# A change to a kernel

A Trainium2 kernel in raw Bass. Each change is traced through the code before it is run; then its result is given, and at the end why.

## The inputs

From the reference program:

~~~python
D_MODEL = 1024
BATCH = 1
SEQ = 512
DEPTH = 2
DEC_BATCH = 8
DEC_SEQ = 4
PAST_LEN = 2048
PAGE_SIZE = 128
H_A = 4
DK_A = 64
DV_A = 128
GATE_RANK = 16
GATE_TAU = 16.0
CHUNK = 64
H_B = 8
P_B = 64
N_B = 64
G_B = 2
CONV_W = 4
D_B = H_B * P_B
CONV_DIM = D_B + 2 * G_B * N_B
POOL_WINDOWS = (2, 4, 8, 16)
POOL_GROUP = 128
D_C = len(POOL_WINDOWS) * POOL_GROUP
POOL_BUF = max(POOL_WINDOWS) - 1
H_D = 8
HD_D = 64
D_D = H_D * HD_D
MOBA_BLOCK = 256
MOBA_TOPK = 3
MOBA_QBLOCK = 32
ROT_DIM = HD_D // 4
ROPE_THETA = 500000.0
N_GROUPS = 4
EXP_PER_GROUP = 8
TOP_FINE = 2
D_EXPERT = 256
D_AB_OUT = H_A * DV_A + D_B
D_CD_OUT = D_C + D_D
DN_ALPHA = (2 * DEPTH) ** 0.25
DN_BETA = (8 * DEPTH) ** -0.25
LN_EPS = 1e-5
RMS_EPS = 1e-6
kernel_name = 'hybrid_gla_ssd_pool_moba_hmoe_step'
~~~

The reference program's inputs, by name, type and shape:

~~~text
x_prompt: float32 [1, 512, 1024]
x_sample: float32 [8, 4, 1024]
state_gla: float32 [8, 4, 64, 128]
state_ssm: float32 [8, 8, 64, 64]
state_conv: float32 [8, 3, 768]
state_pool: float32 [8, 15, 512]
cache_k: float32 [160, 128, 8, 64]
cache_v: float32 [160, 128, 8, 64]
page_table: int32 [8, 16]
ab_w_in: float32 [1024, 2840]
ab_w_gate2: float32 [16, 256]
ab_b_gate: float32 [256]
ab_gla_norm: float32 [128]
ab_conv_w: float32 [4, 768]
ab_conv_b: float32 [768]
ab_dt_bias: float32 [8]
ab_a_log: float32 [8]
ab_d_skip: float32 [8]
ab_ssm_norm: float32 [512]
ab_w_out: float32 [1024, 1024]
cd_w_in: float32 [1024, 2048]
cd_w_pool: float32 [4, 128, 128]
cd_pool_scale: float32 [512]
cd_w_out: float32 [1024, 1024]
moe_w_coarse: float32 [2, 1024, 4]
moe_b_coarse: float32 [2, 4]
moe_w_fine: float32 [2, 4, 1024, 8]
moe_b_fine: float32 [2, 4, 8]
moe_w_gate_up: float32 [2, 4, 8, 1024, 512]
moe_w_down: float32 [2, 4, 8, 256, 1024]
ln_g: float32 [2, 2, 1024]
ln_b: float32 [2, 2, 1024]
~~~

## The kernel

This version passes the check below. Parts that the changes do not touch are left out, as marked.

~~~python
from contextlib import ExitStack
import numpy as np
import concourse.bass as bass
from concourse import mybir
F32 = mybir.dt.float32
I32 = mybir.dt.int32
ALU = mybir.AluOpType
ACT = mybir.ActivationFunctionType
AX = mybir.AxisListType
D = 1024
KD = D // 128
SEQ, NB, NS = 512, 8, 4
NTOK = SEQ + NB * NS
TILES = [(t, 128) for t in range(4)] + [(4, NB * NS)]
ORDER = TILES[4:] + TILES[:4]
# ... lines 16 to 23 left out
NPAIR = (NE + (2 * NTOK - NE) // SLOT + 1) // 2
NTILE = 2 * NPAIR
ROWS = 640
FAR = 8192.0
# ... lines 28 to 35 left out
def constants():
    p = np.arange(128)
    j, i = p[:, None], p[None, :]
    parts = {}
    parts["ident"] = np.eye(128)
    for name, c in (("p", 64), ("s", NS)):
        same = j // c == i // c
        used = 128 if name == "p" else NB * NS
        parts["tri_" + name] = (same & (j <= i))[:, 0:used]
        parts["suf_" + name] = (same & (j > i))[:, 0:used]
    parts["sum4"] = p[:, None] % 32 == np.arange(32)[None, :]
    parts["bfree"] = np.broadcast_to((np.arange(32)[None, :] // NS == np.arange(NB)[:, None]).reshape(1, NB * 32), (128, NB * 32))
    parts["ones"] = np.ones((128, 128))
    parts["before"] = j < i
    parts["causal"] = np.where(i <= j, 0.0, NEG)
    parts["cmask"] = p[:, None] // 64 == np.arange(2)
    parts["bmask"] = p[:, None] // NS == np.arange(NB)
    parts["lt8"] = np.broadcast_to((np.arange(8)[:, None] > np.arange(8)[None, :]).reshape(1, 64), (128, 64))
    cnt = np.zeros((4, 16))
    for g, w in enumerate(WINDOWS):
        cnt[g, :PBUF] = 1.0 / np.minimum(w, np.arange(PBUF) + 1)
    parts["invcnt"] = np.broadcast_to(cnt.reshape(1, 64), (128, 64))
    parts["pidx"] = p[:, None]
    parts["p32"] = p[:, None] % 32
    parts["iota"] = np.broadcast_to(places()[None, :], (128, 128))
    parts["first"] = np.broadcast_to(places()[None, 0:64] + 1, (128, 64))
    parts["m128"] = np.broadcast_to(128 * np.arange(NPAIR + 1)[None, :], (128, NPAIR + 1))
    tok = p[:, None] + 128 * np.arange(5)
    parts["valid"] = tok < NTOK
    dest = np.concatenate([tok, tok + ROWS], axis=1)
    parts["dest"] = np.where(np.tile(tok < NTOK, 2), dest - FAR, 0)
    parts["m64"] = np.broadcast_to(SLOT * np.arange(1, 9)[None, :], (128, 8))
    parts["e64"] = np.broadcast_to(SLOT * np.arange(NE)[None, :], (128, NE))
    parts["tile"] = np.broadcast_to(np.arange(NTILE - NE)[None, :], (128, NTILE - NE))
    parts["ownneg"] = np.where(np.arange(NS)[None, :] <= p[:, None] % NS, 0.0, NEG)
    for g in range(2):
        parts[f"ownb{g}"] = p[:, None] // 32 + 4 * g == np.arange(NB)[None, :]
    parts["hmask"] = (p[:, None] // NS) % 8 == np.arange(8)
    parts["sumh"] = ((p[:, None] // 32) * NS + p[:, None] % NS) == np.arange(16)[None, :]
# ... lines 75 to 79 left out
    parts["rope"] = rope.reshape(5, 128, 16).transpose(1, 0, 2).reshape(128, 80)
    at, cols, out = 0, {}, []
    for name, a in parts.items():
        a = np.asarray(a, np.float32).reshape(128, -1)
        cols[name] = (at, at + a.shape[1])
        at += a.shape[1]
        out.append(a)
    return np.ascontiguousarray(np.concatenate(out, axis=1)), cols
class Count:
    def __init__(self, eng, sem):
        self.eng, self.sem, self.n = eng, sem, 0
    def add(self, ins):
        ins.then_inc(self.sem, 1)
        self.n += 1
    def wait(self):
        self.eng.wait_ge(self.sem, self.n)
# ... lines 96 to 98 left out
class Scope(ExitStack):
# ... lines 100 to 103 left out
    def sb(self, name, shape, dt=F32):
        return self.enter_context(self.nc.sbuf_tensor(f"{self.name}_{name}", shape, dt))
    def ps(self, name, cols=512):
        return self.enter_context(self.nc.psum_tensor(f"{self.name}_psum_{name}", [128, cols], F32))
    def sem(self, name):
        if f"{self.name}_{name}" in self.kept:
            return self.kept[f"{self.name}_{name}"]
        sem = self.enter_context(self.nc.semaphore(f"{self.name}_{name}"))
        self.used.append(sem.num)
        return sem
# ... lines 114 to 129 left out
    for _ in range(n):
        nc.tensor.matmul(out[:, 0:256], C("ident"), C("ones").unsqueeze(1).to_broadcast([128, 2, 128]), start=True, stop=True)
def sum_in_quarters(nc, out, N, lhsT, rhs):
    w = N // 4
    for k in range(KD):
        for q in range(4):
            last = nc.tensor.matmul(out[32 * q:32 * q + 32, 0:w], lhsT(k), rhs(k)[:, q * w:(q + 1) * w],
                                    start=(k == 0), stop=(k == KD - 1), tile_position=(0, 32 * q))
    return last
def combine_rows(E):
    return [w[:, 0:2 * D].rearrange("p (k n) -> p k n", k=2) for w in E.wg[0:4] + E.wd[0:1]]
def load_rows(sp, y, y_dram, y_in, tiles):
    for t, P in tiles:
        for k in range(2):
# ... lines 144 to 182 stand in the diff
            for a, (dst, out_sem) in enumerate(((g, g_out), (b, b_out))):
                for h in range(2):
                    last = nc.tensor.matmul(dst[:, 512 * h:512 * h + 512], C("ones")[0:1, :], lines[a][h],
                                            start=True, stop=True)
                last.then_inc(out_sem, 1)
        @block.vector
        def _(dve):
# ... lines 190 to 201 stand in the diff
                c.step(V.bn_aggr(mv[:P, t, :], st[:P, t, :, :].rearrange("p a b -> p (a b)")))
                V.tensor_scalar(rstd[:P, t:t + 1], mv[:P, t, 1:2], HALVED_EPS, None, ALU.add).then_inc(var_in, 1)
            def measured(i):
                t, P = ORDER[i]
                dve.wait_ge(spread, i - 1)
                V.tensor_scalar(rstd[:P, t:t + 1], mv[:P, t, 1:2], HALVED_EPS, None, ALU.add).then_inc(var_in, 1)
                c.step(V.tensor_scalar(mv[:P, t, 0:1], below[:P, t:t + 1], -32.0, None, ALU.mult))
            def centre(i):
                t, P = ORDER[i]
                if i == 0:
                    dve.wait_ge(g_out, 1)
                c.step(V.scalar_tensor_tensor(out=X[:P, t, :], in0=y[t][:P, 0, :], scalar=mv[:P, t, 0:1], in1=g[:P, :],
                                              op0=ALU.subtract, op1=ALU.mult))
# ... lines 215 to 224 stand in the diff
            measure(0)
            centre(0)
            measure(1)
            finish(0)
            centre(1)
            finish(1)
            for i in range(2, 5):
# ... lines 232 to 242 stand in the diff
                nc.scalar.activation(unread[:P, :], y[t][:P, 0, :], ACT.Square, bias=below[:P, t:t + 1], scale=1 / 32,
                                     accum_out=mv[:P, t, 1:2]).then_inc(spread, 1)
            def take_root(i):
# ... lines 246 to 256 stand in the diff
        self.cw = s.sb("cw", [128, 6, 5])
        self.wgd = s.sb("wgd", [128, KD, 32])
        self.wg2 = s.sb("wg2", [128, 264])
        self.bg = s.sb("bg", [128, 264])
        self.heads = s.sb("heads", [128, 16])
        self.norms = s.sb("norms", [128, 640])
        self.small = [(self.cw[:, :, :], A["conv_taps_T"]),
                      (self.convst[:, :, :], A["conv_state_T"]),
                      (self.wg2[:, :], A["w_gate2_dt"]),
                      (self.bg[:, 0:256], A["ab_b_gate"].partition_broadcast(128)),
                      (self.bg[:, 256:264], A["ab_dt_bias"].partition_broadcast(128)),
                      (self.heads[:, 0:8], A["ab_a_log"].partition_broadcast(128)),
                      (self.heads[:, 8:16], A["ab_d_skip"].partition_broadcast(128))]
        self.late = [(self.norms[:, 0:128], A["ab_gla_norm"].partition_broadcast(128)),
                     (self.norms[:, 128:640], A["ab_ssm_norm"].partition_broadcast(128))]
def mixer_ab(nc, A, C, consts, X, xT, pages, kpages, row, wide, back, ahead):
    HALF = NTOK // 2
    with Scope(nc, "ab") as s:
        w = [x[:, :].rearrange("p (k n) -> p k n", k=KD) for x in wide] + [s.sb("w2", [128, KD, 512])]
        I = MixerInputs(A, s)
# ... lines 277 to 313 left out
        (summed, by_act, by_dve, dv, ac, gd_in, small_in, const_in, table_in, state_in, norm_in, heads_exp, convolved,
         ends_in, log_in, soft_in, silu_x) = (s.sem(x) for x in (
             "summed", "by_act", "by_dve", "dve_steps", "act_steps", "gates_in", "small_in", "consts_in", "table_in",
             "states_in", "norms_in", "heads_exp", "convolved", "ends_ready", "log_ready", "soft_ready", "silu_x"))
        (based, rowed, crossed, sums_out, exps, later_in, decayed, carried, wexp, weighed, att, masked, upd, states, outs, y_out, o_out,
         o_sq, gated, y_sq, root, final, zmask, old_used, added, new_g, new_s) = (s.sem(x) for x in (
             "based", "rowed", "crossed", "sums_out", "exps", "later_in", "decayed", "carried", "wexp", "weighed", "att", "masked",
             "updated", "states", "outs", "y_out", "o_out", "o_squared", "gated", "y_squared", "root", "final",
             "zmask", "old_used", "added", "new_g", "new_s"))
        spread_k, spread_b = s.sem("spread_k"), s.sem("spread_b")
        quarter = [slice(32 * n, 32 * n + 32) for n in range(4)]
        STARTS = (0, 1, 2, 4, 6, KD)
        start_in = [s.sem(f"start_in{j}") for j in range(5)]
        w_in = [s.sem(f"w_in{i}") for i in range(3)]
        late, stored = s.kept["late_loaded"], s.kept["ab_stored"]
# ... lines 329 to 339 left out
        NO = {n: i for i, n in enumerate(NAMES)}
# ... lines 341 to 348 left out
        def tile(i):
            t, P = TILES[SEQNO[i]]
            return t, P, slice(tok0(t), tok0(t) + P)
        block = s.block()
        @block.sync
        def _(sp):
# ... lines 355 to 357 left out
            for j, (a, b) in enumerate(zip(STARTS, STARTS[1:])):
# ... lines 359 to 362 left out
            for dst, src in I.small:
                sp.dma_start(dst, src).then_inc(small_in, 16)
# ... lines 365 to 373 left out
            sp.dma_start(ptab[:, :], A["page_table"].rearrange("b n -> (b n)").partition_broadcast(128))\
              .then_inc(table_in, 16)
            sp.dma_start(row[:, :], A["page_table"].rearrange("b n -> (b n)").unsqueeze(0)).then_inc(late, 16)
            for dst, src in I.late:
                sp.dma_start(dst, src).then_inc(norm_in, 16)
# ... lines 379 to 381 left out
            sp.dma_start(A["conv_T"], ends[:, :, :]).then_inc(stored, 16)
            sp.wait_ge(new_g, 1)
            sp.dma_start(A["gla_sT"], G0[:, :, :, :]).then_inc(stored, 16)
            sp.wait_ge(new_s, 1)
            sp.dma_start(A["ssm_sT"], S0[:, :, :]).then_inc(stored, 16)
            ready(sp, "rS")
            sp.dma_start(X[0:32, 4, :], back(4)).then_inc(x_in[4], 16)
            sp.wait_ge(stored, 16 * 3)
            for t in range(4):
                sp.dma_start(X[:, t, :], back(t)).then_inc(x_in[t], 16)
            for h, n in enumerate(("v3", "z3")):
# ... lines 393 to 396 left out
            sp.dma_start(A["gla_pT"], Sg[:, 2, :]).then_inc(stored, 16)
            sp.dma_start(A["ssm_pT"], Ss[:, 2, :]).then_inc(stored, 16)
            sp.wait_ge(late, 16)
            sp.wait_ge(stored, 16 * 5)
        @block.tensor
        def _(pe):
# ... lines 403 to 414 left out
            def opening():
                gates = [begin(f"g{h}") for h in range(2)]
                firsts = [(begin(f"x{f}{h}"), f, slice(HALF * h, HALF * h + HALF)) for f in range(2) for h in range(2)]
# ... lines 418 to 506 left out
            def rows(i):
# ... lines 508 to 512 left out
                if t < 4:
                    mm(pr0[:, :], C("suf_p"), later[:, 0:4, :].rearrange("p a b -> p (a b)"), start=True, stop=True).then_inc(rowed, 1)
                    for g in range(2):
                        for c in range(2):
                            chunk = slice(tok0(t) + 64 * c, tok0(t) + 64 * c + 64)
# ... lines 518 to 527 left out
            def attend(i):
# ... lines 529 to 532 left out
                for h in range(4):
                    for r in ((slice(0, 64), slice(64, 128)) if t < 4 else (slice(0, P),)):
# ... lines 535 to 537 left out
            def update(i):
# ... lines 539 to 543 left out
                two = [(slice(64 * c, 64 * c + 64), (pa, pb)[c]) for c in range(2)]
# ... lines 545 to 554 left out
            def outputs(i):
# ... lines 556 to 564 left out
                if t < 4:
                    for h in range(8):
                        for c in range(2):
                            r = slice(64 * c, 64 * c + 64)
# ... lines 569 to 587 left out
                two = [(c, slice(64 * c, 64 * c + 64), (2 * t + c) % 3) for c in range(2)]
# ... lines 589 to 597 left out
            def new_gla():
# ... lines 599 to 601 left out
                for b in range(4):
                    for hh in range(2):
                        for n, out in enumerate((pa, pb, px, pc)):
# ... lines 605 to 610 left out
            def new_ssm():
                pe.wait_ge(spread_b, 7)
                pe.wait_ge(new_g, 1)
                for b in range(2):
                    for g in range(2):
                        for n, out in enumerate((pr0, pr1, px, pc)):
# ... lines 617 to 621 left out
            def flip(i):
                t, P, tk = tile(i)
                pe.wait_ge(final, i + 1)
# ... lines 625 to 695 left out
        def _(act):
            go, c = nc.scalar.activation, Count(act, ac)
            def half_of(n, dst, scale=1.0):
                ready(act, n)
                go(dst, bank(n)[:, 0:HALF], ACT.Copy, scale=scale).then_inc(by_act, 1)
            def activate(f):
# ... lines 702 to 704 left out
                else:
                    for g in range(2):
                        r = slice(64 * g, 64 * g + 64)
                        go(Cz[r, g, :], xbcC[r, 5, :], ACT.Silu).then_inc(silu_x, 1)
            def logs():
                copied(act, "L4")
                c.step(go(soft[:, :, :], logit[:, :, :], ACT.Abs))
                c.step(go(soft[:, :, :], soft[:, :, :], ACT.Exp, scale=-1.0))
                go(soft[:, :, :], soft[:, :, :], ACT.Ln, bias=1.0).then_inc(log_in, 1)
            def silu_rows(n, dst, after=None):
# ... lines 715 to 718 left out
                go(dst[:, :], bank(n)[:P, :], ACT.Silu).then_inc(by_act, 1)
# ... lines 720 to 754 left out
            def turned(i):
                t, P, tk = tile(i)
                ready(act, f"f{t}0")
                go(xT[:, 0:4, tk], bank(f"f{t}0")[:, :4 * P].rearrange("p (c n) -> p c n", c=4), ACT.Copy).then_inc(by_act, 1)
# ... lines 759 to 817 left out
        def _(dve):
            c, V = Count(dve, dv), nc.vector
            def rest_of(n, dst, sample, scale=1.0):
# ... lines 821 to 826 left out
                V.tensor_scalar(sample, last, scale, None, ALU.mult).then_inc(by_dve, 1)
# ... lines 828 to 842 left out
            def copy(n, dst):
                ready(dve, n)
                P = dst.shape[0]
                V.tensor_copy(dst[:, :], bank(n)[:P, :]).then_inc(by_dve, 1)
# ... lines 847 to 960 left out
            def settle(i):
# ... lines 962 to 975 left out
                V.scalar_tensor_tensor(out=y, in0=y, scalar=ms[:P, t, 4:5], in1=I.norms[:P, 128:640],
                                       op0=ALU.mult, op1=ALU.mult).then_inc(final, 1)
# ... lines 978 to 1113 left out
class Experts:
    RING = 7
    def __init__(self, nc, A, M, l, X, wide):
# ... lines 1117 to 1124 left out
        self.wd = [M.sb(f"wd{i}", [128, 2 * D]) for i in range(self.RING - 1)] + [X[:, 2:4, :].rearrange("p t n -> p (t n)")]
        self.w_out = [w[:, :].rearrange("p (k n) -> p k n", k=KD) for w in self.wg[-2:]]
        self.up_in = [[M.sem(f"up{h}_in{i}") for i in range(4)] for h in range(2)]
        self.down_in = [M.sem(f"down_in{i}") for i in range(4)]
# ... lines 1129 to 1144 left out
    def load_down(self, eng, n):
        row = (self.l * NE + n) * 128
        eng.dma_start(self.wd[n % self.RING][:, :], self.w_dn[row:row + 128, :]).then_inc(self.down_in[n // 2 % 4], 16)
# ... lines 1148 to 1156 left out
    def load_down_part(self, eng, n, half, landed):
        row = (self.l * NE + n) * 128
        cols = slice(512 * half, 512 * half + 512)
        eng.dma_start(self.wd[n % self.RING][:, :].rearrange("p (j d) -> p j d", j=2)[:, :, cols],
                      self.w_dn[row:row + 128, :].rearrange("p (j d) -> p j d", j=2)[:, :, cols]).then_inc(landed, 16)
# ... lines 1162 to 1174 left out
def settle_parts(nc, s, place, C, X, lng, lnb, ln_T, mixT, w_dram, l, w_router, b_router, lg, xT, rows, E, back, done, ahead, first, old=None):
# ... lines 1176 to 1178 left out
    rstd, nmr = place("rstd", [128, 5]), place("nmr", [128, 5])
# ... lines 1180 to 1211 left out
    (gb_in, router_in, summed, added, dv, var_in, root, mean_in, normed, final, T_in, T_out, logits, logit_c,
     assigned, ranked, counted, positioned, placed, tiled, ex_in, ex_out, onehots, destined, shared, toks, told, blank, stored, scaled, prepared, prepared_c) = (s.sem(x) for x in (
# ... lines 1214 to 1217 left out
    w_in = [s.sem(f"w_in{h}") for h in range(2)]
    x_in = [s.sem(f"x_in{i}") for i in range(5)]
    hot, tables, picked, rows_out = (s.sem(x) for x in ("hot", "tables", "picked", "rows_out"))
    xt, x0, sl, hr = first.turned, first.x0, first.sl, first.hr
    def sync(sp):
        def router():
            sp.dma_start(wr[:, :, :], w_router[l]).then_inc(router_in, 16)
            sp.dma_start(gbT[:, :, :], ln_T).then_inc(router_in, 16)
            sp.dma_start(br[:, :], b_router[l].partition_broadcast(128)).then_inc(router_in, 16)
# ... lines 1227 to 1230 left out
        sp.dma_start(gb[:, 0, :], lng.partition_broadcast(128)).then_inc(gb_in, 16)
        sp.dma_start(gb[:, 1, :], lnb.partition_broadcast(128)).then_inc(gb_in, 16)
        E.fill(sp)
        for i, (t, P) in enumerate(ORDER):
# ... lines 1235 to 1238 left out
            sp.wait_ge(final, 2 * i + 2)
            sp.dma_start(rows[tok0(t):tok0(t) + P, :], X[:P, t, :]).then_inc(stored, 16)
        E.load_down(sp, 5)
        sp.wait_ge(stored, 16 * 5)
        sp.wait_ge(picked, 2)
        E.load_down(sp, 6)
    def gpsimd(pool):
        nc.gpsimd.memset(E.xg[1][:, :], 0.0).then_inc(blank, 1)
        pool.wait_ge(told, 1)
        pool.wait_ge(stored, 16 * 5)
# ... lines 1249 to 1251 left out
    def tensor(pe):
# ... lines 1253 to 1268 left out
        def prepare():
            pe.wait_ge(scaled, 1)
# ... lines 1271 to 1298 left out
            last = nc.tensor.matmul(pr[:, 32 * i:32 * i + 32], C("before"), mine,
                                    start=(i == 0), stop=(i == 4), skip_group_check=True)
# ... lines 1301 to 1310 left out
        def pick(i, halves=(0, 1)):
            t, P = ORDER[i]
            pe.wait_ge(hot, i + 1)
            for h in halves:
                pe.wait_ge(final, 2 * i + h + 1)
# ... lines 1316 to 1366 left out
        nc.tensor.matmul(pm[0][:, 0:32], tilesT[:, 0:1].to_broadcast([32, 128]), C("before")[0:32, 0:32],
                         start=True, stop=True)
# ... lines 1369 to 1384 left out
    def vector(dve):
        c, V = Count(dve, dv), nc.vector
# ... lines 1387 to 1411 left out
        def spread_begin(i):
# ... lines 1413 to 1417 left out
            V.tensor_scalar(rstd[:P, t:t + 1], mv[:P, t, 1:2], LN_EPS, None, ALU.add).then_inc(var_in, 1)
# ... lines 1419 to 1434 left out
        def affine(i, halves=(0, 1)):
# ... lines 1436 to 1438 left out
            for h in halves:
# ... lines 1440 to 1442 left out
                V.tensor_tensor(x, x, gb[:P, 1, 512 * h:512 * h + 512], ALU.add).then_inc(final, 1)
# ... lines 1444 to 1497 left out
        def router_tables():
# ... lines 1499 to 1502 left out
            V.tensor_reduce(wrb[:, 36:72], wr[:, :, :].rearrange("p k n -> p n k"), AX.X, ALU.add).then_inc(scaled, 1)
# ... lines 1504 to 1564 left out
        c.add(V.scalar_tensor_tensor(out=rr[:, 1, :], in0=rr[:, 0, :], scalar=-128.0, in1=pos[:, :],
                                     op0=ALU.mult, op1=ALU.add))
# ... lines 1567 to 1604 left out
    def scalar(act):
        for i, (t, P) in enumerate(ORDER):
            for h in range(2):
                act.wait_ge(T_in, 2 * i + h + 1)
                nc.scalar.activation(xT[:, 4 * h:4 * h + 4, tok0(t):tok0(t) + P],
                                     pt[h][:, :4 * P].rearrange("p (c n) -> p c n", c=4), ACT.Copy).then_inc(T_out, 1)
            act.wait_ge(var_in, i + 1)
            nc.scalar.activation(rstd[:P, t:t + 1], rstd[:P, t:t + 1], ACT.Sqrt).then_inc(root, 1)
# ... lines 1613 to 1617 left out
        for h in range(2):
            act.wait_ge(picked, h + 1)
            nc.scalar.activation(E.xg[0][:, 512 * h:512 * h + 512], pp[1 + h][:, :], ACT.Copy).then_inc(rows_out, 1)
# ... lines 1621 to 1629 left out
def expert_parts(nc, s, C, X, E, xT, xd, yd, first, px, py, unread, Y, y, y_in, lines, line_in, query):
# ... lines 1631 to 1633 left out
    parts = ((main, main + 1), (main + 1, NPAIR))
    wg, wd = E.wg, E.wd
# ... lines 1636 to 1639 left out
    wx = [s.sem(f"extra_weights{i}") for i in range(2)]
    wxd = [s.sem(f"extra_down{i}") for i in range(2)]
    wx_second, down_second = s.sem("extra_second_half"), s.sem("last_down_second_half")
    xl = [s.sem(f"rows{i}") for i in range(4)]
    ys = [s.sem(f"kept{i}") for i in range(2)]
    all_landed = s.sem("all_landed")
    xt, gh, gu, sl, hr = first.turned, first.gh, first.gu, first.sl, first.hr
    xta, xtd, ht, htc, dh, dn, yc = (s.sem(x) for x in ("x_act", "x_dve", "h_T", "h_copied", "down_half", "down", "y_copied"))
# ... lines 1648 to 1708 left out
    def sync(sp):
# ... lines 1710 to 1726 left out
        if lines:
            sp.dma_start(X[0:1, 4, :], lines[0].partition_broadcast(1)).then_inc(line_in, 16)
# ... lines 1729 to 1820 left out
    def copy_x(i, half, eng, sem):
# ... lines 1822 to 1824 left out
        dst, src = xgT[i % 2][:, 4 * half:4 * half + 4, :], px[half][:, :].rearrange("p (j n) -> p j n", j=4)
        ins = nc.scalar.activation(dst, src, ACT.Copy) if half == 0 else nc.vector.tensor_copy(dst, src)
        ins.then_inc(sem, 1)
    def copy_y(i, dve):
        if i >= 2:
            dve.wait_ge(ys[i % 2], 16 * (i // 2))
        for half, done in enumerate((dh, dn)):
            dve.wait_ge(done, i + 1)
# ... lines 1833 to 1836 left out
    def scalar(act):
        def copy_h(i):
# ... lines 1839 to 1841 left out
            nc.scalar.activation(hT, ph[:, 0:256].rearrange("p (j n) -> p j n", j=2), ACT.Copy).then_inc(htc, 1)
# ... lines 1843 to 1896 left out
class FirstPair:
    def __init__(self, nc, se, C, E, xT, pg, ph):
        self.nc, self.C, self.E, self.xT, self.pg, self.ph = nc, C, E, xT, pg, ph
        self.turned, self.x0, self.gh, self.gu, self.sl, self.hr = (se.sem(x) for x in (
# ... lines 1901 to 1938 left out
        (sync1, pool1, pe1, dve1, act1), px, py, unread = settle_parts(nc, s, place, C, X, lng, lnb, ln_T, mixT, w_dram, l, w_router,
                                                               b_router, lg, xT, xd, E, back, done, ahead, first, old)
# ... lines 1941 to 1995 left out
def mixer_cd(nc, A, C, X, xT, pages, kpages, table, wide, jb, y, y_dram, kept, old):
    mixT = xT
    scale = 64 ** -0.5
    flat = X[:, :, :].rearrange("p t n -> p (t n)")
    S = [flat[:, 2048 * G:2048 * G + 2048] for G in range(2)]
    Q = flat[:, 4096:5120].rearrange("p (b c n) -> p b c n", b=NB, c=4)
    with Scope(nc, "cd") as s:
# ... lines 2003 to 2005 left out
        rstd, nmr = s.sb("rstd", [128, 5]), s.sb("nmr", [128, 5])
# ... lines 2007 to 2015 left out
        pscale = s.sb("scale", [128, 4])
# ... lines 2017 to 2029 left out
        P = [s.sb(f"P{i}", [128, 2, 512]) for i in range(2)] + [S[1][:, 0:1024].rearrange("p (h n) -> p h n", h=2)]
# ... lines 2031 to 2035 left out
        (first_paired, paired, gb_in, var_in, root, mean_in, normed, T_in, T_act, T_dve) = (s.sem(x) for x in (
            "first_paired", "paired", "gb_in", "var_in", "root", "mean_in", "normed", "T_in", "T_act", "T_dve"))
        y_in = [s.kept[f"n01_y_in{i}"] for i in range(5)]
        rows_stored, sample_stored, rest_stored = s.kept["n01_rows_stored"], s.sem("sample_stored"), s.sem("rest_stored")
        line_in, restored = s.sem("line_in"), s.sem("restored")
        gamma, beta = (vt[:, :, :].rearrange("p t n -> p (t n)")[:, D * a:D * a + D] for a in range(2))
        w_in = [s.sem(f"w_in{i}") for i in range(2)]
        k_in, g_in, v_in = ([s.kept[f"cd_{n}{i}"] for i in range(2)] for n in ("k_in", "g_in", "v_in"))
        small_in, kv_stored, pool_stored = s.sem("small_in"), s.kept["cd_kv_stored"], s.kept["cd_pool_stored"]
        (jobs, evicted, rotated, turned, turned_c, q_built, scored, scored_c, soft_in, exps, own_r, own_T, own_c,
         PT_s, PT_c, v_used, summed, O_w, O_T, O_c, windowed, ended, dv) = (s.sem(x) for x in (
# ... lines 2047 to 2049 left out
        (p_scored, p_max, p_exp, p_normed, p_T, p_Tc, p_out, p_outc) = (s.sem(x) for x in (
# ... lines 2051 to 2074 left out
        def _(sp):
# ... lines 2076 to 2079 left out
            sp.dma_start(gamma, old[0].partition_broadcast(128)).then_inc(line_in, 16)
            sp.dma_start(beta, old[1].partition_broadcast(128)).then_inc(line_in, 16)
# ... lines 2082 to 2085 left out
            def keep(i):
                t, P = ORDER[i]
                stored = (sample_stored, rows_stored, rows_stored, rest_stored, rest_stored)[i]
                sp.wait_ge(restored, i + 1)
                sp.dma_start(kept[tok0(t):tok0(t) + P, :], X[:P, t, :]).then_inc(stored, 16)
# ... lines 2091 to 2122 left out
        def _(pool):
            pool.wait_ge(first_paired, 2)
            for t, P in ORDER[2:]:
                pool.wait_ge(y_in[t], 32)
                nc.gpsimd.tensor_tensor(y[t][:P, 0, :], y[t][:P, 0, :], y[t][:P, 1, :], ALU.add).then_inc(paired, 1)
# ... lines 2128 to 2140 left out
        def _(pe):
# ... lines 2142 to 2154 left out
            def project(x, t, ks=range(KD)):
# ... lines 2156 to 2158 left out
                if x == "q" and t != 4:
                    done = 1 if t == "part" else t + 2
                    pe.wait_ge(T_act, done)
                    pe.wait_ge(T_dve, done)
# ... lines 2163 to 2427 left out
        def _(act):
            def load(piece, r):
                act.dma_start(w[r][:, :, :], pieces[:, :, 512 * piece:512 * piece + 512]).then_inc(w_in[r], 16)
            def normal(i):
                t, P = ORDER[i]
                act.wait_ge(var_in, i + 1)
                nc.scalar.activation(rstd[:P, t:t + 1], rstd[:P, t:t + 1], ACT.Sqrt).then_inc(root, 1)
                act.wait_ge(mean_in, i + 1)
                nc.scalar.activation(X[:P, t, :], y[t][:P, 0, :], ACT.Identity, bias=nmr[:P, t:t + 1],
                                     scale=rstd[:P, t:t + 1]).then_inc(normed, 1)
            def normal_copies(i):
# ... lines 2439 to 2441 left out
                for k in range(4):
                    last = nc.scalar.activation(normal_at(i, k), normal_T(i, k), ACT.Identity, bias=gbT[:, 1, k:k + 1],
                                                scale=gbT[:, 0, k:k + 1])
                last.then_inc(T_act, 1)
            def evict(x, t):
                j = job_of[x, t]
                dst = vt if x == "v" else qk
# ... lines 2449 to 2453 left out
                if t == "part":
                    if x != "q":
                        act.wait_ge(jobs, job_of["qkv"["qkv".index(x) - 1], 4] + 1)
                    last = nc.scalar.activation(part[:, :], jb[j % 2], ACT.Copy)
                elif t == 4:
                    last = nc.scalar.activation(dst[0:32, 4, :], jb[j % 2][0:32, :], ACT.Copy)
                else:
                    last = nc.scalar.activation(dst[:, t, :], jb[j % 2], ACT.Copy)
                last.then_inc(evicted, 1)
            def copy_turned(x, t):
# ... lines 2464 to 2466 left out
                nc.scalar.activation(qkT[:, half:half + 4, tok0(t):tok0(t) + n],
                                     bc[:, 0:4 * n].rearrange("p (f n) -> p f n", f=4), ACT.Copy).then_inc(turned_c, 1)
            def feature(g, half):
# ... lines 2470 to 2474 left out
                if not half:
                    nc.scalar.activation(uP[g % 2][:, a:a + 272], jb[j % 2][:, 0:272], ACT.Copy).then_inc(evicted, 1)
                    return
                nc.scalar.activation(uP[g % 2][:, a:a + 240], jb[j % 2][:, 0:240], ACT.Copy)
                nc.scalar.activation(uS[:, g, :, PBUF:], jb[j % 2][:, 240:272].rearrange("p (b s) -> p b s", s=NS),
                                     ACT.Copy).then_inc(evicted, 1)
            def mix(g):
                for half in range(2):
                    j = MJ + 2 * g + half
                    act.wait_ge(jobs, j + 1)
                    nc.scalar.activation(mixT[:, g, 272 * half:272 * half + 272], jb[j % 2][:, 0:272], ACT.Copy,
                                         scale=pscale[:, g:g + 1]).then_inc(evicted, 1)
            def exp_rows(G):
                act.wait_ge(soft_in, G + 1)
                nc.scalar.activation(S[G], S[G], ACT.Exp, bias=nb[:, G:G + 1], scale=scale, accum_out=den[:, G, 0:1])
                nc.scalar.activation(ownS[:, G, :], ownS[:, G, :], ACT.Exp, bias=nb[:, G:G + 1], scale=scale,
                                     accum_out=den[:, G, 1:2]).then_inc(exps, 1)
            def copy_probs(G):
# ... lines 2493 to 2495 left out
                for q in range(4):
                    act.wait_ge(PT_s, 4 * G + q + 1)
                    nc.scalar.activation(PT[G][:, 4 * q:4 * q + 4, :].rearrange("p r n -> p (r n)"), probs_at(G, q),
                                         ACT.Copy).then_inc(PT_c, 1)
                act.wait_ge(own_T, G + 1)
                nc.scalar.activation(ownT[:, G, :], (bh, bd)[G][0:32, 0:128], ACT.Copy).then_inc(own_c, 1)
            def p_exp_rows(i):
# ... lines 2503 to 2509 left out
                for h in range(2):
                    last = nc.scalar.activation(P[i % 3][:, h, 0:n], pair[:, 512 * h:512 * h + n], ACT.Exp,
                                                bias=pnb[:, i, h:h + 1], scale=scale, accum_out=pden[:, i, h:h + 1])
                last.then_inc(p_exp, 1)
            def p_copy(i):
# ... lines 2515 to 2520 left out
                for h in range(2):
                    last = nc.scalar.activation(PP[i % 2][:, h, 0:n], (bd, bh)[h][:, 0:n], ACT.Copy)
# ... lines 2523 to 2599 left out
        def _(dve):
            c, V = Count(dve, dv), nc.vector
            lt8 = C("lt8").rearrange("p (n m) -> p n m", n=8)
            def rotate(x, t):
# ... lines 2604 to 2612 left out
                for dst, a, b in ((r[0], x1, cos), (r[1], x2, sin), (r[2], x2, cos), (r[3], x1, sin)):
                    c.add(V.tensor_tensor(dst, a, b, ALU.mult))
# ... lines 2615 to 2617 left out
            def build_q():
                dve.wait_ge(turned_c, 1)
                for f in range(4):
                    for h in range(2):
                        r = slice(64 * h, 64 * h + 64)
# ... lines 2623 to 2635 left out
            def soften(G):
# ... lines 2637 to 2645 left out
                V.tensor_scalar(nb[:, G:G + 1], nb[:, G:G + 1], -scale, None, ALU.mult).then_inc(soft_in, 1)
            def weigh(G):
# ... lines 2648 to 2654 left out
                c.step(V.reciprocal(den[:, G, 0:1], den[:, G, 0:1]))
# ... lines 2656 to 2692 left out
            def p_maxima(i):
# ... lines 2694 to 2699 left out
                V.tensor_scalar(pnb[:, i, :], pnb[:, i, :], -scale, None, ALU.mult).then_inc(p_max, 1)
            def p_norm(i):
                n = 128 * (i % 4 + 1)
                dve.wait_ge(p_exp, i + 1)
                c.step(V.reciprocal(pden[:, i, :], pden[:, i, :]))
# ... lines 2705 to 2714 left out
            def normal(i):
                t, P = ORDER[i]
                if i < 2:
                    dve.wait_ge(y_in[t], 32)
                    V.tensor_tensor(y[t][:P, 0, :], y[t][:P, 0, :], y[t][:P, 1, :], ALU.add).then_inc(first_paired, 1)
                    dve.wait_ge(first_paired, i + 1)
                else:
                    dve.wait_ge(paired, i - 1)
# ... lines 2723 to 2726 left out
                V.tensor_scalar(rstd[:P, t:t + 1], mv[:P, t, 1:2], HALVED_EPS, None, ALU.add).then_inc(var_in, 1)
            def normal_scale(i):
                t, P = ORDER[i]
                dve.wait_ge(root, i + 1)
                c.step(V.reciprocal(rstd[:P, t:t + 1], rstd[:P, t:t + 1]))
                V.tensor_scalar(nmr[:P, t:t + 1], mv[:P, t, 0:1], rstd[:P, t:t + 1], -1.0, ALU.mult, ALU.mult)\
# ... lines 2733 to 2741 left out
            def restore(i):
                t, P = ORDER[i]
# ... lines 2744 to 2748 left out
                V.scalar_tensor_tensor(out=x, in0=beta[:P, :], scalar=ALPHA, in1=x, op0=ALU.mult, op1=ALU.add)\
# ... lines 2750 to 2829 left out
IN = ["x_prompt", "x_sample", "state_gla", "state_ssm", "state_conv", "state_pool", "cache_k", "cache_v",
      "page_table", "ab_w_in", "ab_w_gate2", "ab_b_gate", "ab_gla_norm", "ab_conv_w", "ab_conv_b", "ab_dt_bias",
      "ab_a_log", "ab_d_skip", "ab_ssm_norm", "ab_w_out", "cd_w_in", "cd_w_pool", "cd_pool_scale", "cd_w_out",
      "moe_w_coarse", "moe_b_coarse", "moe_w_fine", "moe_b_fine", "moe_w_gate_up", "moe_w_down", "ln_g", "ln_b"]
OUT = [("y_p", (1, SEQ, D)), ("y_s", (NB, NS, D)), ("k_p", (1, SEQ, 8, 64)), ("v_p", (1, SEQ, 8, 64)),
# ... lines 2835 to 2837 left out
def build(nc, A, cols, ncols):
    xd = nc.dram_tensor("token_rows", [NTOK, D], F32).ap()
    xs = nc.dram_tensor("kept_rows", [NTOK, D], F32).ap()
    yd = nc.dram_tensor("expert_rows", [2 * ROWS, D], F32).ap()
    names = [f"{n}_stored" for n in ("ab", "n11")] + ["late_loaded", "n11_line_in", "n01_rows_stored"]
# ... lines 2843 to 2847 left out
    Scope.used, Scope.kept = [], {n: nc.alloc_semaphore(n) for n in names}
    with Scope(nc, "top") as S:
        X = S.sb("X", [128, 5, D])
        consts = S.sb("consts", [128, ncols])
        xT = S.sb("xT", [128, KD, NTOK])
        lg = S.sb("lg", [128, 5, 36])
        wide = [S.sb(f"wide{i}", [128, KD * 512]) for i in range(2)]
        def C(name):
            return consts[:, cols[name][0]:cols[name][1]]
# ... lines 2857 to 2864 left out
        for l in range(2):
            J = Scope(nc, f"ahead{l}")
            if l == 1:
                reset_stage(nc)
                ahead = [J.ps(f"{i}") for i in range(2)]
                mixer_cd(nc, A, C, X, xT, pages, kpages, table, wide, [b[:, :] for b in ahead], between, yd, xs,
                         (A["ln_g"][0, 1], A["ln_b"][0, 1]))
                ahead.append(J.ps("2"))
            else:
                ahead = [J.ps(f"{i}") for i in range(3)]
            if l == 0:
                mixer_ab(nc, A, C, consts, X, xT, pages, kpages, table, wide, lambda t: rows_at(0, t), ahead)
            reset_stage(nc)
            with Scope(nc, f"m{l}") as M:
                E = Experts(nc, A, M, l, X, wide)
                settle_and_experts(nc, l, C, X, A["ln_g"][l, 0], A["ln_b"][l, 0], A["ln_T"][l], xT, A["cd_w_out" if l else "ab_w_out"],
                                   A["w_router"], A["b_router"], lg, xT, xd, yd, E, None if l == 0 else lambda t: rows_at(l, t),
                                   0 if l else 3, ahead, l == 1,
                                   combine_rows(E) if l else [between[1], None, None, None, between[0]],
                                   [Scope.kept[f"n{l}1_y_in{i}"] for i in range(5)],
                                   (A["ln_g"][l, 1], A["ln_b"][l, 1]) if l else (), Scope.kept["n11_line_in"],
                                   None if l else (wide[0][:, :].rearrange("p (k n) -> p k n", k=KD),
                                                   A["cd_w_in"].rearrange("(k p) n -> p k n", p=128)[:, :, 512:1024],
# ... lines 2888 to 2894 stand in the diff
    nc = bacc.Bacc("TRN2", target_bir_lowering=False, num_devices=1, dynamic_dma_scratch_size=2048)
    table, cols = constants()
    arrays = {n: np.ascontiguousarray(inputs[n]) for n in IN}
    arrays["consts"] = table
    rows = np.concatenate([arrays["x_prompt"].reshape(SEQ, D), arrays["x_sample"].reshape(NB * NS, D)])
    arrays["x_T"] = np.ascontiguousarray(rows.reshape(NTOK, KD, 128).transpose(2, 1, 0))
    arrays["conv_state_T"] = np.ascontiguousarray(arrays.pop("state_conv").reshape(NB * 3, 6, 128).transpose(2, 1, 0))
    taps = np.concatenate([arrays.pop("ab_conv_w"), arrays.pop("ab_conv_b").reshape(1, -1)])
    arrays["conv_taps_T"] = np.ascontiguousarray(taps.reshape(5, 6, 128).transpose(2, 1, 0))
    gd = np.zeros((D, 32), np.float32)
    gd[:, 0:16], gd[:, 16:24] = arrays["ab_w_in"][:, 1536:1552], arrays["ab_w_in"][:, 2832:2840]
    arrays["w_gate_dt"] = np.ascontiguousarray(gd.reshape(KD, 128, 32).transpose(1, 0, 2))
    g2 = np.zeros((4, 32, 264), np.float32)
    g2[:, 0:16, 0:256] = arrays.pop("ab_w_gate2")
# ... lines 2909 to 2911 left out
    w_router = np.concatenate([coarse, fine.transpose(0, 2, 1, 3).reshape(2, D, 32)], axis=2)
# ... lines 2913 to 2923 left out
    arrays["ln2_T"] = np.ascontiguousarray(np.stack([arrays["ln_g"][0, 1], arrays["ln_b"][0, 1]])
                                           .reshape(2, KD, 128).transpose(2, 0, 1))
    arrays["ln_T"] = np.ascontiguousarray(np.stack([arrays["ln_g"][:, 0], arrays["ln_b"][:, 0]], axis=1)
                                          .reshape(2, 2, KD, 128).transpose(0, 3, 1, 2))
    A = {}
    feed = {}
    for n, a in arrays.items():
        A[n] = nc.dram_tensor("in_" + n, a.shape, mybir.dt.from_np(a.dtype), kind="ExternalInput").ap()
        feed["in_" + n] = a
    for n, shape in OUT + TURNED:
        A[n] = nc.dram_tensor("out_" + n, shape, F32, kind="ExternalOutput").ap()
    build(nc, A, cols, table.shape[1])
# ... lines 2936 to 2944 left out
    got = (out["y_p"], out["y_s"], gla_p, ssm_p, conv[0:3].reshape(1, 3, 768), pool_p, out["k_p"], out["v_p"],
           gla_s, ssm_s, conv[3:].reshape(NB, 3, 768), pool_s, out["k_s"], out["v_s"])
    return tuple(np.ascontiguousarray(a) for a in got)
~~~

## The check

Each version is built for the chip and then run in the instruction-level simulator with its race detector on. The run must end, and the outputs must be finite and agree with the reference within bounds. A version can fail by a data race, a semaphore race, a deadlock, NaN or inf, wrong values, a read of memory that it has not written, or a refusal by the build. The simulator fills memory that was never written with NaN and refuses most reads of bytes that still belong to an earlier tile. The race detector takes semaphore waits and drains, with what follows from them, as order. Queue order serves between TensorE's matmuls and transposes, except in the row-tile case below; on another engine it does not order a compute instruction's write after an earlier compute instruction's read, whatever the distance. It also counts as data races, when nothing orders them, two engines on one PSUM bank and 32-partition quadrant, reads included; two matmuls from different row tiles of one tiling mode into one bank and quadrant; and two Pool instructions in which different Q7 cores both read or both write the same 16 partitions, the cores being counted from each operand's start partition. A wait on an engine's compute instruction covers its earlier compute instructions. Most reads of SBUF or PSUM bytes last written under another tensor's name are refused, padding included.

## Change 1, to the kernel above

~~~diff
--- before.py
+++ after.py
@@ -144,39 +144,57 @@
             row = ROWS * k + tok0(t)
             sp.dma_start(y[t][:P, k, :], y_dram[row:row + P, :]).then_inc(y_in[t], 16)
 def pair_rows(nc, pool, y, y_in, first_paired, paired):
-    pool.wait_ge(first_paired, 1)
-    for t, P in ORDER[1:]:
+    pool.wait_ge(first_paired, 2)
+    for t, P in ORDER[2:]:
         pool.wait_ge(y_in[t], 32)
         nc.gpsimd.tensor_tensor(y[t][:P, 0, :], y[t][:P, 0, :], y[t][:P, 1, :], ALU.add).then_inc(paired, 1)
-def final_stage(nc, name, C, X, xT, y_dram, E, out):
+def final_stage(nc, name, C, X, xT, y_dram, E, beta_row, out):
     with Scope(nc, name) as s:
         st, mv = s.sb("st", [128, 5, 2, 6]), s.sb("mv", [128, 5, 2])
         rstd, below = s.sb("rstd", [128, 5]), s.sb("below", [128, 5])
         unread = s.ps("unread", 2 * 512)
         y = combine_rows(E)
+        beta = E.wd[4][:, 0:D]
         lines = [[X[0:1, 4, 512 * h:512 * h + 512] for h in range(2)], [xT[0:1, 4 + 2 * h:6 + 2 * h, 256:512] for h in range(2)]]
         g, b = s.ps("g", 2 * 512), s.ps("b", 2 * 512)
         (first_paired, paired, line_in, g_out, b_out, dv, averaged, spread, var_in, root, final, stored) = (s.sem(x) for x in (
             "first_paired", "paired", "line_in", "g_out", "b_out", "dve_steps", "averaged", "spread", "var_in", "root", "final",
             "stored"))
+        beta_in, centred, scaled, pool_final = (s.sem(x) for x in ("beta_in", "centred", "scaled", "pool_final"))
+        left, right = slice(0, D // 2), slice(D // 2, D)
         y_in = [s.sem(f"y_in{i}") for i in range(5)]
         block = s.block()
-        def parts(i):
-            return (slice(0, D // 2), slice(D // 2, D)) if i == 4 else (slice(0, D),)
         @block.sync
         def _(sp):
             load_rows(sp, y, y_dram, y_in, ORDER[2:])
-            done = 0
-            for i, (t, P) in enumerate(ORDER):
+            sp.dma_start(beta, beta_row.partition_broadcast(128)).then_inc(beta_in, 16)
+            def store(i, cols):
+                t, P = ORDER[i]
                 dst = out[0][0, tok0(t):tok0(t) + P, :] if t < 4 else out[1].rearrange("b s d -> (b s) d")
-                for cols in parts(i):
-                    done += 1
-                    sp.wait_ge(final, done)
-                    sp.dma_start(dst[:, cols], X[:P, t, cols]).then_inc(stored, 16)
-            sp.wait_ge(stored, 16 * 6)
+                sp.dma_start(dst[:, cols], X[:P, t, cols]).then_inc(stored, 16)
+            sp.wait_ge(final, 1)
+            store(0, slice(0, D))
+            sp.wait_ge(final, 2)
+            store(1, slice(0, D))
+            sp.wait_ge(final, 3)
+            store(4, left)
+            sp.wait_ge(final, 4)
+            store(4, right)
+            sp.wait_ge(pool_final, 1)
+            store(2, slice(0, D))
+            sp.wait_ge(final, 5)
+            store(3, left)
+            sp.wait_ge(pool_final, 2)
+            store(3, right)
+            sp.wait_ge(stored, 16 * 7)
         @block.gpsimd
         def _(pool):
             pair_rows(nc, pool, y, y_in, first_paired, paired)
+            pool.wait_ge(beta_in, 16)
+            for n, (i, cols) in enumerate(((2, slice(0, D)), (3, right))):
+                x = X[:, ORDER[i][0], cols]
+                pool.wait_ge(scaled, n + 1)
+                nc.gpsimd.tensor_tensor(x, x, beta[:, cols], ALU.add).then_inc(pool_final, 1)
         @block.tensor
         def _(pe):
             pe.wait_ge(line_in, 32)
@@ -190,12 +208,9 @@
             c, V = Count(dve, dv), nc.vector
             def measure(i):
                 t, P = ORDER[i]
-                if i == 0:
-                    dve.wait_ge(y_in[t], 32)
-                    V.tensor_tensor(y[t][:P, 0, :], y[t][:P, 0, :], y[t][:P, 1, :], ALU.add).then_inc(first_paired, 1)
-                    dve.wait_ge(first_paired, 1)
-                else:
-                    dve.wait_ge(paired, i)
+                dve.wait_ge(y_in[t], 32)
+                V.tensor_tensor(y[t][:P, 0, :], y[t][:P, 0, :], y[t][:P, 1, :], ALU.add).then_inc(first_paired, 1)
+                dve.wait_ge(first_paired, i + 1)
                 for h in range(2):
                     c.add(V.bn_stats(st[:P, t, h, :], y[t][:P, 0, h * 512:(h + 1) * 512]))
                 c.wait()
@@ -215,10 +230,13 @@
             def finish(i):
                 t, P = ORDER[i]
                 dve.wait_ge(root, i + 1)
+                if i in (2, 3):
+                    V.reciprocal(rstd[:P, t:t + 1], rstd[:P, t:t + 1]).then_inc(centred, 1)
+                    return
                 c.step(V.reciprocal(rstd[:P, t:t + 1], rstd[:P, t:t + 1]))
                 if i == 0:
                     dve.wait_ge(b_out, 1)
-                for cols in parts(i):
+                for cols in ((left, right) if i == 4 else (slice(0, D),)):
                     x = X[:P, t, cols]
                     V.scalar_tensor_tensor(out=x, in0=x, scalar=rstd[:P, t:t + 1], in1=b[:P, cols], op0=ALU.mult, op1=ALU.add)\
                      .then_inc(final, 1)
@@ -232,11 +250,16 @@
                 measured(i)
                 centre(i)
                 finish(i)
+            dve.wait_ge(scaled, 2)
+            x = X[:, ORDER[3][0], left]
+            V.tensor_tensor(x, x, b[:, left], ALU.add).then_inc(final, 1)
         @block.scalar
         def _(act):
             def measure(i):
                 t, P = ORDER[i]
-                act.wait_ge(paired, i)
+                act.wait_ge(paired, i - 1)
+                if i > 2:
+                    act.wait_ge(spread, i - 2)
                 nc.scalar.activation(unread[:P, :], y[t][:P, 0, :], ACT.Identity, scale=-1 / (32 * D),
                                      accum_out=below[:P, t:t + 1]).then_inc(averaged, 1)
                 act.wait_ge(averaged, i - 1)
@@ -246,11 +269,20 @@
                 t, P = ORDER[i]
                 act.wait_ge(var_in, i + 1)
                 nc.scalar.activation(rstd[:P, t:t + 1], rstd[:P, t:t + 1], ACT.Sqrt).then_inc(root, 1)
+            def scale(i):
+                x = X[:, ORDER[i][0], :]
+                act.wait_ge(centred, i - 1)
+                nc.scalar.activation(x, x, ACT.Copy, scale=rstd[:, ORDER[i][0]:ORDER[i][0] + 1]).then_inc(scaled, 1)
             take_root(0)
             take_root(1)
-            for i in range(2, 5):
-                measure(i)
-                take_root(i)
+            measure(2)
+            measure(3)
+            take_root(2)
+            measure(4)
+            take_root(3)
+            scale(2)
+            take_root(4)
+            scale(3)
 class MixerInputs:
     def __init__(self, A, s):
         self.convst = s.sb("convst", [128, 6, NB * 3])
@@ -2888,7 +2920,7 @@
                                                    Scope.kept["cd_w_in0"]))
                 J.close()
                 if l == 1:
-                    final_stage(nc, "n11", C, X, xT, yd, E, (A["y_p"], A["y_s"]))
+                    final_stage(nc, "n11", C, X, xT, yd, E, A["ln_b"][1, 1], (A["y_p"], A["y_s"]))
 def kernel(**inputs):
     import concourse.bacc as bacc
     import concourse.bass_utils as bass_utils
~~~

### Trace

1. The diff, in order.
   - `pair_rows`: waits for `first_paired` 2 and adds for `ORDER[2:]`.
   - `final_stage` gains `beta_row`, `beta = E.wd[4][:, 0:D]`, and the semaphores `beta_in`, `centred`, `scaled`, `pool_final`. `parts` goes.
   - sync: loads `beta` and makes seven stores.
   - gpsimd: two adds of `beta` into X.
   - vector: `measure` pairs both of its tiles. `finish` for i = 2, 3 ends at the reciprocal. A last add uses PSUM `b`.
   - scalar: `paired` threshold i - 1, a wait on `spread`, `scale(i)`, and a new order.
   - `build`: passes `A["ln_b"][1, 1]`.

2. Indices. `ORDER` is (4,32), (0,128), (1,128), (2,128), (3,128). So i = 2 is X tile 1, i = 3 is tile 2 and i = 4 is tile 3. Each tile that is scaled or biased separately has 128 partitions, so `X[:, ORDER[i][0], cols]` covers exactly what `centre` wrote.

3. Pairing. Vector `measure(0)` waits for `y_in[4]` at 32, adds, and waits for `first_paired` 1. `measure(1)` waits for `y_in[0]` at 32, adds, and waits for 2. Does anything load y[0]? `load_rows` here covers only `ORDER[2:]`, and the old Pool loop already waited for `y_in[0]`, so those rows come through the kept semaphore from the experts' stage. Pool then adds tiles 1, 2 and 3, which brings `paired` to 1, 2 and 3. The scalar engine's `act.wait_ge(paired, i - 1)` asks for 1, 2, 3 at i = 2, 3, 4, so each threshold names the right tile.

4. Is the PSUM scratch `unread` still ordered between tiles, now that `measure(3)` follows `measure(2)` without a root between? The Square of i = 2 brings `spread` to 1, and `measure(3)` waits for `spread` i - 2 = 1 before its Identity rewrites `unread`. `measure(4)` waits for 2. Inside one `measure`, the Square waits for `averaged` 1, 2, 3, which also covers its read of `below`. The removed ordering through `var_in` is replaced in full.

5. Deadlock, run by hand.
   - Scalar after roots 0 and 1: measure 2, measure 3, root 2, measure 4, root 3, scale 2, root 4, scale 3.
   - Vector after `finish(1)`: `measured(2)` needs `spread` 1 and gives `var_in` 3. `centre(2)` follows, then `finish(2)` needs `root` 3.
   - Root 2 needs `var_in` 3, and before it measure 3 needs only `paired` 2 and `spread` 1. Both come.
   - `finish(2)` gives `centred` 1. `measured(3)` needs `spread` 2 and gives `var_in` 4, which root 3 takes. `finish(3)` gives `centred` 2.
   - `scale(2)` waits for `centred` 1. `measured(4)` needs `spread` 3 and gives `var_in` 5, root 4 gives `root` 5, and `finish(4)` runs.
   - `scale(3)` waits for `centred` 2, and the last vector wait `scaled` 2 follows. Pool's first three adds depend on `first_paired` 2, which vector reaches after `centre(0)`, itself held only by TensorE's `g_out`. No cycle remains.

6. Does `scale` read finished data? `centre(i)` goes through `c.step`, and the reciprocal with `.then_inc(centred, 1)` comes later on that queue, so its completion covers X and rstd. The in-place reciprocal itself starts after `root` i + 1. The next vector writes touch another rstd column and another X tile. `ACT.Copy` with a [128,1] scale operand has the form that `mix(g)` uses, and the Trainium skill's ScalarE page allows a per-partition scale pointer.

7. The bias. X becomes (y - mean)·g in `centre`, times rstd in `scale`, plus beta afterwards, the same expression as the fused form in `finish`. Pool waits for `scaled` 1 for tile 1 (all columns) and `scaled` 2 for tile 2, `right` only. Vector waits for `scaled` 2 and adds `b[:, left]` on tile 2, `left` only. Columns 0:512 and 512:1024 are disjoint, and each is biased once. Vector's `b_out` wait in `finish(0)` precedes its read of `b`. Pool touches only X and `beta`, both SBUF, in keeping with the PSUM page's rule that GpSimd has no PSUM port. The vector add has one PSUM input and starts at partition 0.

8. Who owns `beta`? `wd[4]` is a [128, 2048] tile of its own; `combine_rows` takes `wd[0]` and `wg[0:4]`, and the ring entry that aliases X is `wd[6]`. So `beta` meets neither y nor X. Its bytes are written by the broadcast DMA under wd4's own name, and Pool waits for `beta_in` 16, that single DMA's full increment. Could an expert still be using `wd[4]`? The load sits in the new block, like the loads of y[1..3] over `wg[1..3]`, whose old users are also in the earlier block. The lines that end that block are left out. `A["ln_b"][1, 1]` is a 1024-vector, and `old[1]` in `mixer_cd` is broadcast in the same way.

9. Stores. `final` counts: i = 0 gives 1, i = 1 gives 2, i = 4 gives 3 and 4, the tail add gives 5. Sync stores in this order: final 1, 2, 3 (`4, left`), 4 (`4, right`), `pool_final` 1 (tile 1), final 5 (tile 2 left), `pool_final` 2 (tile 2 right). That is seven DMAs against `16 * 7`. Columns written by Pool are stored only after a Pool increment, and columns finished by vector only after `final`.

10. Semaphore races. `centred` and `final` are raised only by vector, `scaled` only by scalar, `pool_final` only by Pool. The waits therefore meet increments in one engine's order. The two stages' `y_in` use separate indices, with 32 as the complete total. `stored` is waited for only at its total.

11. Pool against Pool: the adds start at partition 0 with 128 partitions, so each Q7 core keeps its own 16 partitions. Banks: scalar writes `unread` while vector reads `g` or `b`, which are separate two-bank tensors; `scale` stays in SBUF. Four more semaphores are small against the 256 on the core, of which some are reserved, though the total cannot be formed from the printed lines.

12. Weighing. The riskiest new access is the in-place chain on X tile 2: vector centre, scalar scale, then Pool and vector adding halves. It is closed by `act.wait_ge(centred, i - 1)`, by `pool.wait_ge(scaled, n + 1)` and `dve.wait_ge(scaled, 2)`, and by disjoint columns. The reuse of `unread` is closed by `act.wait_ge(spread, i - 2)`. The residual doubt lies in left-out lines about the experts' last use of `wd[4]` and about semaphore allocation. The forecast is a pass.

Verdict before the run: it passes the check (chance of passing: 90 in 100).

### Result

The version passed the check. It also gave the right result on a Trainium2 chip.

## Why change 1 passed

A near version failed with a data race:

~~~text
RaceCondition: Single-core race (core 0)
WRITE(n11_psum_unread) without proper synchronization with prior op WRITE(n11_psum_unread) which is Activation instruction #416, but this WRITE is only synchronized with Activation instructions through #415.
Prior Instruction I-11328 : ACT Activation wait:S[n11_averaged]>=1 out=[dt.float32@n11_psum_unread_set:[[1024, 128], [1, 1024]], dt.float32@n11_mv_set+3:[[10, 128], [1, 1]]] in=[dt.float32@m1_wg1_set:[[4096, 128], [1, 1024]], dt.float32@n11_below_set+1:[[5, 128], [1, 1]], 0.03125, 0] func=ActivationFunctionType.Square  update:S[n11_spread]++1
[cut]
~~~

From that version to this one:

~~~diff
--- before.py
+++ after.py
@@ -259,4 +259,6 @@
                 t, P = ORDER[i]
                 act.wait_ge(paired, i - 1)
+                if i > 2:
+                    act.wait_ge(spread, i - 2)
                 nc.scalar.activation(unread[:P, :], y[t][:P, 0, :], ACT.Identity, scale=-1 / (32 * D),
                                      accum_out=below[:P, t:t + 1]).then_inc(averaged, 1)
@@ -277,6 +279,6 @@
             measure(3)
             take_root(2)
+            measure(4)
             take_root(3)
-            measure(4)
             scale(2)
             take_root(4)
~~~

The easiest place to break is the two-bank scratch `unread`, which the scalar engine writes twice per tile. In the kernel before, `take_root(i)` stood between two `measure` calls. Its `act.wait_ge(var_in, i + 1)` followed vector's `dve.wait_ge(spread, i - 1)`, so the Square of one tile was known complete before the next Identity wrote `unread`.

The change puts `measure(3)` directly after `measure(2)`, and `measure(4)` before `take_root(3)`, so that chain is gone. `act.wait_ge(spread, i - 2)` replaces it: 1 before the Identity of i = 3, 2 before that of i = 4.

The near version lacks this wait. Its message names the pair's first half: I-11328, a Square with `below` at offset 1 (tile 1, i = 2) that raises `n11_spread`. The later WRITE was ordered only through #415, likely the Identity of i = 2, and is likely the Identity of i = 3. There `measure(4)` came after `take_root(3)`, whose `var_in` 4 implies `spread` 2. The new order needs the explicit wait for that tile too.

The deciding rule comes from the stated check and the message: on an engine other than TensorE, two writes of the same bytes need a semaphore wait or drain, and queue order does not serve.

The trace in hindsight. Step 4 decided it: it found the lost root between the tiles, gave the thresholds 1 and 2, and noted that the order through `var_in` was replaced. This is the place where the near version failed.

Step 5 is false in "measure 3 needs only `paired` 2 and `spread` 1": its Square also waits for `averaged` 2, raised by its own Identity just before, so the finding of no cycle stands.

Step 8 rested on left-out lines about the experts' last use of `wd[4]`, and step 11 on an unformed semaphore total. The simulator pass settles both for this checker. The separate chip run gave the right result, which shows that the build fits and that this run was sound.

To carry over. When calls that share a scratch tile on the scalar engine are moved next to each other, check which wait between them had covered the last write of that scratch, and that another wait that covers that write, or an explicit drain, takes its place for each trip.
